# A change to a kernel

A Trainium2 kernel in raw Bass. Each change is traced through the code before it is run; then its result is given, and at the end why.

## The inputs

From the reference program:

~~~python
D_MODEL = 1024
BATCH = 1
SEQ = 512
DEPTH = 2
N_HEADS = 16
HEAD_DIM = 64
ATTN_WIDTH = N_HEADS * HEAD_DIM
DILATED_PATTERNS = ((128, 1), (512, 4), (2048, 16))
N_GROUPS = len(DILATED_PATTERNS)
FOX_Q_BLOCK = 128
ROT_DIM = HEAD_DIM // 4
ROPE_THETA = 500000.0
D_FF = -(-8 * D_MODEL // (3 * 256)) * 256
RMS_EPS = 1e-6
NEG_INF = -1e30
N_MIXERS = 2
N_A_LAYERS = (DEPTH + 1) // 2
N_B_LAYERS = DEPTH // 2
N_LRU = (DEPTH + 1) // 2
N_RET = DEPTH // 2
D_RNN = 3 * D_MODEL // 2
N_GATE_BLOCKS = 16
BLOCK_W = D_RNN // N_GATE_BLOCKS
CONV_W = 4
C_RG = 8.0
RET_HEADS = D_MODEL // 256
QK_HEAD = 256
V_HEAD = 2 * QK_HEAD
QK_DIM = RET_HEADS * QK_HEAD
V_DIM = RET_HEADS * V_HEAD
CHUNK = 128
ROPE_BASE = 10000.0
GN_EPS = 1e-5
_drawn_inputs = setup_inputs
def setup_inputs(seed=0):
    out = dict(first_inputs(seed))
    for name, value in second_inputs(seed + 1).items():
        if name != "x":
            out[name + "_2"] = value
    return out
def setup_inputs(seed=0):
    import zlib
    import numpy as np
    out = dict(_drawn_inputs(seed))
    spreads = {}
    factors = {'a_norm': 3.685, 'b_norm': 3.298, 'lru_b_a_2': 8.0, 'lru_b_x_2': 7.492}
    for name, (base, spread) in spreads.items():
        noise = np.random.default_rng([zlib.crc32(name.encode()), seed]).standard_normal(out[name].shape)
        drawn = base * np.exp(spread * noise) if base else spread * noise
        out[name] = __import__('jax').numpy.asarray(drawn.astype(out[name].dtype))
    for name, factor in factors.items():
        out[name] = (out[name] * factor).astype(out[name].dtype)
    return out
~~~

## The kernel

This version passes the check below. Parts that the changes do not touch are left out, as marked.

~~~python
from contextlib import ExitStack
import numpy as np
import concourse.bass as bass
from concourse import mybir
F32 = mybir.dt.float32
F32R = mybir.dt.float32r
ALU = mybir.AluOpType
ACT = mybir.ActivationFunctionType
AX = mybir.AxisListType
P = 128
T = 512
TB = T // P
# ... lines 13 to 15 left out
HD = 64
# ... lines 17 to 22 left out
RING = 5
UNIT = 8 * P
# ... lines 25 to 44 left out
def program(nc, ws, x, vec, cst, sel, turn_a, turn_r, decay, post1, out):
    with ExitStack() as ctx:
        def sem(name):
            return ctx.enter_context(nc.semaphore(name))
        top = [nc.sbuf_base + (-nc.sbuf_base) % 512]
        def sb(name, shape, dt=F32, at=None):
            size = int(np.prod(shape[1:])) * 4
            where = top[0] if at is None else at
            t = nc.alloc_sbuf_tensor_at(name, shape, dt, offset=where)
            if at is None:
                top[0] += size + (-size) % 32
            return t
        R = sb("R", [P, DT, T])
        operand_at = top[0]
        XH = sb("XH", [P, DT, T], F32R)
        XL = sb("XL", [P, DT, T], F32R)
        ring_at = top[0]
        WR = sb("WR", [P, RING, UNIT])
        WL = sb("WL", [P, RING, UNIT], F32R, at=ring_at)
        WH = sb("WH", [P, RING, UNIT], F32R)
# ... lines 65 to 68 left out
        squares_at = top[0]
# ... lines 70 to 73 left out
        arena = top[0]
# ... lines 75 to 125 left out
        B_OH = a("B_OH", [P, DT, T], F32R)
        scratch_at = a.at
        B_OL = a("B_OL", [P, DT, T], F32R)
# ... lines 129 to 141 left out
        B_Z, B_NC, B_1 = [sb(name, [NH, T], at=scratch_at + 4 * T * i) for i, name in enumerate(("B_Z", "B_NC", "B_1"))]
# ... lines 143 to 162 left out
        a.at = arena + (-arena) % 512 + 94 * 1024
# ... lines 164 to 182 left out
        R_T = [sb("R_T1", [P, 2, T], at=base_qk + 16384), sb("R_T2", [P, 2, T], at=base_qk + 16384 + 4096)]
        R_T0 = [sb("R_T3", [P, 2, T], at=base_qk - 24576), sb("R_T4", [P, 2, T], at=base_qk - 20480)]
        PS = ctx.enter_context(nc.psum_tensor("PS", [P, 8, 512], F32))
        ident = CST[:, IDENT:IDENT + P]
        ones = CST[:, ONES:ONES + P]
        landed = [sem(f"landed{i}") for i in range(RING)]
        hi_ready = sem("hi_ready")
        lo_ready = sem("lo_ready")
        unit_used = sem("unit_used")
# ... lines 192 to 264 left out
        def place(phase, ticks, first, last):
            for i, entries in enumerate(ticks):
                spot = (phase, first + i * (last + 1 - first) // len(ticks))
# ... lines 268 to 280 left out
        first = [("merge", 0, t, j) for t in range(4) for j in range(3)]
        place(4, [[("fetch", k) for k in range(3)]], 0, 0)
        place(4, [[first[k]] + ([("fetch", k + 2)] if 1 <= k < 10 else []) for k in range(12)], 1, 23)
        place(4, scored(3), 4, 21)
        place(5, scored(4), 0, 14)
        def last(kind, *rest):
# ... lines 287 to 289 left out
        place(5, [[last("scores", 0)], [last("scores", 1), last("turned", 0, 0)], [last("turned", 0, 1)],
                  [last("scores", 2)]], 17, 20)
        place(6, [[last("values", 0), last("turned", 1, 0)], [last("turned", 1, 1), last("scores", 3)],
                  [last("values", 1), last("turned", 2, 0), ("stats", 1)], [last("turned", 2, 1), ("weights", 1)],
                  [last("values", 2), last("turned", 3, 0)], [last("turned", 3, 1)],
                  [last("values", 3), ("turn", 1)], blended((0, 0), (0, 1)), blended((0, 2), (1, 0)),
                  blended((1, 1), (1, 2)), blended((2, 0)) + [("low", 0)], blended((2, 1), (2, 2)),
                  blended((3, 0)) + [("low", 1)], blended((3, 1), (3, 2)), [("low", 2)], [], [("low", 3)]], 1, 17)
# ... lines 298 to 306 left out
        FRONT, BEFORE, BANK = [], [], []
        n, owner, merges = 0, {}, 0
        for entry in ENTRIES:
            FRONT.append(n)
            if entry[0] in ("scores", "weights", "turn") or entry[:2] == ("merge", 1):
                mine = shared_banks(entry[0])
                if entry[0] == "merge":
                    mine, merges = (merges % 2,), merges + 1
                BANK.append(S_BANK + mine[0])
                BEFORE.append(max(owner.get(b, 0) for b in mine))
                n += 1
                for b in mine:
                    owner[b] = n
            else:
                BANK.append(None)
                BEFORE.append(0)
        FRONTS = n
        def turned(m, i):
            if m == 0:
                return {10: [0, 1], 11: [2, 3], 12: [4], 13: [5], 15: [6, 7]}.get(i, [])
            return {3: [0], 4: [1], 7: [2], 8: [3], 11: [4], 12: [5], 15: [6, 7]}.get(i, [])
        def first_bank(m, n):
            return 2 * n if m == 0 else 2 * (n % 2)
        def item(m, i):
            pair, segs = ITEMS_A[A_BODIES[m][1]][i]
            return pair, segs, A_ITEM0[m] + i
        def opens(m, i):
            return i == 0 or item(m, i - 1)[0] != item(m, i)[0]
        def closes(m, i):
            return i == len(ITEMS_A[A_BODIES[m][1]]) - 1 or item(m, i + 1)[0] != item(m, i)[0]
        PROJECTED = [("q", 0, 0), ("q", 0, 1), ("f", 0, 0), ("k", 0, 0), ("k", 0, 1)] + [("v", 0, j) for j in range(4)]
        for c in (1, 2, 3):
            PROJECTED += [(name, c, j) for name in "qk" for j in range(2)]
            if c == 2:
                PROJECTED += [("v", 1, j) for j in range(4)]
        L_ORDER = [("x", j, i) for j in range(3) for i in range(4)] + [("gates", 0, i) for i in range(2)]
        L_ORDER += [("g", 0, i) for i in range(4)] + [("gates", 1, i) for i in range(2)]
        L_ORDER += [("g", 1, i) for i in range(2)] + [("gates", 2, i) for i in range(2)]
        L_ORDER += [("g", 1, i) for i in range(2, 4)] + [("gates", 3, i) for i in range(2)]
        L_ORDER += [("g", 2, i) for i in range(4)]
        LO_ORDER = [0, 1, 2, 3, 6, 7, 8, 4, 5, 9, 10, 11]
        B_STEPS, B_ITEMS = 88, 4 * DT
        B_SPOT = {}
        def forget_ticks(lo, hi):
            ticks = []
            for i in range(lo, hi):
                ticks.append([entry for entry, there in (
                    (("norm", i - 1), 1 <= i <= B_ITEMS), (("scores", i), i < B_ITEMS),
                    (("gate", i // 4 + 1), i % 4 == 0 and 4 <= i < B_ITEMS - 4),
                    (("mask", i // 4 + 1), i % 4 == 2 and 4 <= i < B_ITEMS - 4),
                    (("values", i - 3), 3 <= i), (("turned", i - 2, 0), 2 <= i < B_ITEMS + 2)) if there])
                if 2 <= i < B_ITEMS + 2:
                    ticks.append([("turned", i - 2, 1)])
            return ticks
        def place_b(ticks, first, last):
            for i, entries in enumerate(ticks):
                B_SPOT.setdefault(first + i * (last + 1 - first) // len(ticks), []).extend(entries)
        place_b(forget_ticks(0, 24), 0, 64)
        place_b(forget_ticks(24, B_ITEMS + 3), 66, 86)
        def turned_first(entry):
            return {"norm": 0, "turned": 1, "scores": 2, "values": 3}.get(entry[0], 4)
        def values_first(entry):
            return 0 if entry[0] == "values" else 1
        B_TURNED = {7: [("q", 1, 0)], 8: [("q", 1, 1)], 15: [("k", 1, 0)], 16: [("k", 1, 1)],
                    23: [("q", 2, 0)], 24: [("q", 2, 1)], 31: [("k", 2, 0)], 32: [("k", 2, 1)],
                    55: [("q", 3, 0)], 56: [("q", 3, 1)], 63: [("k", 3, 0)], 64: [("k", 3, 1)]}
        def stat(m, kind, h, blocks):
            half, g = A_BODIES[m]
            row = 4 * (3 * half + g)
            if isinstance(blocks, slice):
                return A_ST[:, row + blocks.start:row + blocks.stop, 8 * kind + h]
            return A_ST[:, row + blocks, 8 * kind + h:8 * kind + h + 1]
        def rstd_col(g, b):
            return RB[:, T + 4 * g + b:T + 4 * g + b + 1]
        U = START
        PT0 = [0, 512, 896, 1152]
        rr_bn, gn_r, rv_done = sem("rr_bn"), sem("gn_r"), sem("rv_done")
        e_done, st_hi, sel_ready = sem("e_done"), sem("st_hi"), sem("sel_ready")
        gv_ready, fold_step = sem("gv_ready"), sem("fold_step")
        even_done, o_half, nl_step, pn_ready, rd_ready, gate_out = (
# ... lines 387 to 392 stand in the diff
        spread_ready, ms_ready, mg_step, w_diff, w_exp, w_ready = (
            sem("spread_ready"), sem("ms_ready"), sem("mg_step"), sem("w_diff"), sem("w_exp"), sem("w_ready"))
        def own_banks(h):
            return 4 * (h % 2)
        body_banks = own_banks
        def rows_of(w, cols):
            return [ws[w + i].rearrange("p (k c) -> p k c", k=2)[:, :, cols:cols + 256] for i in range(2)]
        def source(u):
            if u < U["AO"]:
                m, j = divmod(u, 12)
                half, g = A_BODIES[m]
                w = 12 * (2 * g + half)
                if j < 8:
                    return rows_of(w + 4 * (j // 4) + 2 * (j % 2), 256 * (j // 2 % 2))
                return [ws[w + j]]
            if u < U["F0"]:
                q = u - U["AO"]
                if q < 4:
                    return rows_of(U["AO"] + 4 * (q // 2), 256 * (q % 2))
                return [ws[U["AO"] + 4 * (q // 2 - 2) + 2 + q % 2]]
            if U["BF"] <= u < U["BO"]:
                name, c, j = PROJECTED[u - U["BF"]]
                if name == "f":
                    return [ws[U["BF"]]]
                if name == "v":
                    return [ws[U["B"] + 12 * c + 8 + j]]
                return rows_of(U["B"] + 12 * (c // 2) + (4 if name == "k" else 0) + 2 * j, 256 * (c % 2))
            if U["BO"] <= u < U["F1"]:
                i = u - U["BO"]
                if i >= 6:
                    return [ws[U["BO"] + 4 * (i - 6) + 3]]
                d, i = divmod(i, 3)
                if i == 2:
                    return [ws[U["BO"] + 4 * d + 2]]
                return rows_of(U["BO"] + 4 * d, 256 * i)
            if U["R"] <= u < U["R"] + 8:
                return [ws[U["R"] + (u - U["R"] + 4) % 8]]
            if U["LO"] <= u < U["R"]:
                return [ws[U["LO"] + LO_ORDER[u - U["LO"]]]]
            if U["L"] <= u < U["LO"]:
                name, j, i = L_ORDER[u - U["L"]]
                if name == "gates":
                    return [ws[U["LG"] + 2 * j + i]]
                return [ws[U["L"] + 8 * j + i + (4 if name == "g" else 0)]]
            return [ws[u]]
        def at_l(name, j, i):
            return U["L"] + L_ORDER.index((name, j, i))
        LANDED = []
        for u in range(UNITS):
            LANDED.append(16 * len(source(u)) + (LANDED[u - RING] if u >= RING else 0))
        block = ctx.enter_context(nc.Block())
        @block.sync
        def _(sp):
            def quarter(i):
                columns = slice(256 * i, 256 * i + 256)
                sp.dma_start(XTOK[:, :, columns], x.rearrange("(b p) d -> p b d", p=P)[:, :, columns])\
                    .then_inc(x_part[i], 16)
            sp.dma_start(CST[:, IDENT:IDENT + P], cst[:, IDENT:IDENT + P]).then_inc(consts_in, 16)
            quarter(0)
            for u in range(UNITS):
                if u == 1:
                    for i in range(1, 4):
                        quarter(i)
                if u == 3:
                    sp.dma_start(CST[:, ONES:NCST], cst[:, ONES:NCST]).then_inc(rest_in, 16)
                if u >= RING:
                    sp.wait_ge(unit_used, u - RING + 1)
                parts = source(u)
                for i, part in enumerate(parts):
                    slot = WR[:, u % RING, :]
                    if len(parts) == 2:
                        slot = slot[:, 512 * i:512 * i + 512].rearrange("p (k c) -> p k c", k=2)
                    sp.dma_start(slot, part).then_inc(landed[u % RING], 16)
            for tb in range(TB):
                for d in range(2):
                    w = slice(T * d, T * d + T)
                    sp.wait_ge(o_ready, 2 * tb + d + 1)
                    sp.dma_start(out[tb * P:(tb + 1) * P, w], OUT[:, tb, w]).then_inc(out_done, 16)
# ... lines 471 to 498 stand in the diff
                for j in range(kpairs):
                    unit(u + j, j, hi, lo, bank, j == 0, j == kpairs - 1, stationary, ready, free)
                    if between is not None and j in between:
                        between[j]()
            def statistics(s, bank, groups=()):
                pe.wait_ge(sq_sum, 7 * (s + 1) if s < 6 else 7 * s)
                mm = pe.matmul(PS[:, bank, :], ones, SQS[:, :], start=True, stop=True)
                for g in groups:
                    for b in range(TB):
                        mm = pe.matmul(PS[:, bank + 1, 4 * g + b:4 * g + b + 1], token_block(SQS[:, :], g, b),
                                       ones[:, 0:1], start=True, stop=True)
                mm.then_inc(stat_done, 1)
            def x_ready(v):
                def wait(k):
                    pe.wait_ge(x_hi, 8 * v + k + 1)
                    pe.wait_ge(x_lo, 8 * v + k + 1)
                return wait
            pe.wait_ge(consts_in, 16)
            def turn_x(ks):
                for k in ks:
                    if k % 2 == 0:
                        pe.wait_ge(x_part[k // 2], 16)
                    if k >= 6:
                        pe.wait_ge(r_done, k - 5)
                    for b in range(TB):
                        mm = pe.transpose(PS[:, 2 + k % 6, b * P:(b + 1) * P], XTOK[:, b, k * P:(k + 1) * P], ident)
                    mm.then_inc(x_turned, 1)
            turn_x(range(4))
            def weight_rows(s, kk, o, hi, lo, k, bank, first, last):
                cols = slice(256 * kk + o * P, 256 * kk + (o + 1) * P)
                pe.matmul(PS[:, bank + o, :], WH[:, s, cols], hi[:, k, :], start=first, stop=False)
                pe.matmul(PS[:, bank + o, :], WH[:, s, cols], lo[:, k, :], start=False, stop=False)
                return pe.matmul(PS[:, bank + o, :], WL[:, s, cols], hi[:, k, :], start=False, stop=last)
            def pair_unit(u, k0, hi, lo, bank, first, last, ready=None, every=2):
                pe.wait_ge(lo_ready, u + 1)
                for kk in range(4):
                    if ready is not None:
                        ready(k0 + kk)
                    for o in range(2):
                        mm = weight_rows(u % RING, kk, o, hi, lo, k0 + kk, bank, first and kk == 0, last and kk == 3)
                    if kk == 3:
                        mm.then_inc(unit_used, 1)
                    if kk % every == every - 1:
                        yield
            def value_unit(u, j, g, half, first, last):
                cols = WH[:, u % RING, :], WL[:, u % RING, :]
                for kk in range(2):
                    wh, wl = (c[:, kk * T:(kk + 1) * T] for c in cols)
                    for o in (2 * half, 2 * half + 1):
                        xh = token_block(XH[:, 2 * j + kk, :], g, o)
                        xl = token_block(XL[:, 2 * j + kk, :], g, o)
                        pe.matmul(PS[:, o, :], xh, wh, start=first and kk == 0, stop=False)
                        pe.matmul(PS[:, o, :], xh, wl, start=False, stop=False)
                        mm = pe.matmul(PS[:, o, :], xl, wh, start=False, stop=last and kk == 1)
                return mm
            def projected(m):
                u, g = U["A"] + 12 * m, A_BODIES[m][1]
                for n in range(4):
                    if m == 0 and n == 3:
                        pe.wait_ge(rb_var, 1)
                    elif m and n >= 2:
                        pe.wait_ge(rot_sh, 8 * m + 2 * n - 2)
                    elif m:
                        pe.wait_ge(v_ready, 4 * m - 2 + 2 * n)
                    elif n:
                        pe.wait_ge(r_done, DT)
                    for j in range(2):
                        yield from pair_unit(u + 2 * n + j, 4 * j, XH, XL, first_bank(m, n), j == 0, j == 1,
                                             None if m or n else x_ready(0))
                for j, half in ((0, 0), (1, 0), (0, 1), (1, 1), (2, 0), (2, 1), (3, 0), (3, 1)):
                    pe.wait_ge(lo_ready, u + 8 + j + 1)
                    if j == 0 and half:
                        pe.wait_ge(rot_sh, 8 * m + 8 if m else 4)
                    elif j == 0:
                        pe.wait_ge(rot_sh, 8 * m + 6 if m else 2)
                    mm = value_unit(u + 8 + j, j, g, half, j == 0, j == 3)
                    if half:
                        mm.then_inc(unit_used, 1)
                    elif j == 3:
                        mm.then_inc(v_half, 1)
                    yield
            def attend(e):
# ... lines 581 to 583 left out
                if kind == "scores":
# ... lines 585 to 589 left out
                    for qb, kbs, c in segs:
                        for h in range(2):
                            rows = slice(HD * h, HD * h + HD)
                            mm = pe.matmul(PS[:, bank + h, c:c + P * len(kbs)], A_Q[rows, m % 2, pair, qb * P:(qb + 1) * P],
                                           A_K[rows, m % 2, pair, kbs[0] * P:(kbs[-1] + 1) * P], start=True, stop=True)
                    mm.then_inc(front_done, 1)
                elif kind == "turned":
# ... lines 597 to 604 left out
                elif kind == "values":
# ... lines 606 to 610 left out
                    if opens(m, i) and 4 * m + pair:
                        pe.wait_ge(o_copied, 4 * m + pair)
                    for qb, kbs, c in segs:
                        for j, kb in enumerate(kbs):
                            for h in range(2):
                                col = HD * (2 * pair + h)
                                mm = pe.matmul(PS[HD * h:HD * h + HD, O_BANK, qb * P:(qb + 1) * P],
                                               A_V[:, kb, col:col + HD], A_PT[:, h, c + j * P:c + (j + 1) * P],
                                               start=j == 0, stop=j == len(kbs) - 1)
                    mm.then_inc(pv_done, 1)
                elif kind == "weights":
# ... lines 622 to 628 left out
                elif kind == "turn":
# ... lines 630 to 633 left out
                elif kind == "merge" and ENTRIES[e][1]:
# ... lines 635 to 664 left out
            for q in range(4):
# ... lines 666 to 671 left out
                for kk in range(2):
                    k = 2 * (q % 2) + kk
                    x_ready(1)(4 + k)
                    for o in range(4):
                        cols = slice(kk * T + o * P, kk * T + (o + 1) * P)
# ... lines 677 to 679 left out
                        pe.matmul(bank, WH[:, u % RING, cols], A_YH[:, k, :], start=k == 0, stop=False)
                        pe.matmul(bank, WH[:, u % RING, cols], A_YL[:, k, :], start=False, stop=False)
                        mm = pe.matmul(bank, WL[:, u % RING, cols], A_YH[:, k, :], start=False, stop=k == 3)
                        if kk == 1 and o == 3:
                            mm.then_inc(unit_used, 1)
# ... lines 685 to 691 left out
            def swiglu(layer, v, s):
                f, dn = U[f"F{layer}"], U[f"D{layer}"]
                first = 4 * layer
                for j in range(11):
# ... lines 696 to 698 left out
                    group(f + 4 * j, 4, XH, XL, first if j % 2 == 0 else 4 - first, ready=x_ready(v),
                          between=None if j else {3: lambda: statistics(s, 7 - first)},
                          free=variance_read(3, s + 1) if j == 1 else None)
# ... lines 702 to 705 left out
                for d in range(2):
                    if d:
                        pe.wait_ge(u_ready, 11 * layer + 11)
                    group(dn + 11 * d, 11, HH, HL, first if d else 4 - first, ready=hidden)
# ... lines 710 to 719 left out
            s = (u + 2) % RING
            for k in range(DT):
                cols = slice(k * P, (k + 1) * P)
                pe.matmul(PS[:, 6, :], WH[:, s, cols], XH[:, k, :], start=k == 0, stop=False)
                pe.matmul(PS[:, 6, :], WH[:, s, cols], XL[:, k, :], start=False, stop=False)
                mm = pe.matmul(PS[:, 6, :], WL[:, s, cols], XH[:, k, :], start=False, stop=k == DT - 1)
            mm.then_inc(unit_used, 1)
# ... lines 727 to 735 left out
            def forget_values(half, banks, steps):
                first = U["BF"] + PROJECTED.index(("v", half, 0))
                for j in range(4):
                    u = first + j
                    pe.wait_ge(lo_ready, u + 1)
                    for pair in range(2):
                        if j == 0 and half:
                            pe.wait_ge(bq_ready, 10 + 2 * pair)
                        for kk in range(2):
                            k = 2 * j + kk
                            for o in (2 * pair, 2 * pair + 1):
                                bank = PS[:, banks[o], :]
                                xh, xl = XH[:, k, o * P:(o + 1) * P], XL[:, k, o * P:(o + 1) * P]
                                wh, wl = (w[:, u % RING, kk * T:(kk + 1) * T] for w in (WH, WL))
                                pe.matmul(bank, xh, wh, start=k == 0, stop=False)
                                pe.matmul(bank, xh, wl, start=False, stop=False)
                                mm = pe.matmul(bank, xl, wh, start=False, stop=k == DT - 1)
                            if kk == 1 and pair == 0 and j == 3:
                                mm.then_inc(v_half, 1)
                            if kk == 1 and pair == 1:
                                mm.then_inc(unit_used, 1)
# ... lines 757 to 761 left out
            for j, _ in enumerate(forget_values(0, (0, 1, 6, 7), False)):
# ... lines 763 to 768 left out
            def forget_projected():
                for i, (name, c, j) in enumerate(PROJECTED[9:]):
# ... lines 771 to 780 left out
                    elif j == 0:
# ... lines 782 to 786 left out
                ready = x_ready(4)
                for d in range(2):
                    u = U["BO"] + 3 * d
                    for i in range(2):
# ... lines 791 to 794 left out
                        yield from pair_unit(u + i, 0, B_OH, B_OL, 2 * i, True, False, ready, every=1)
                    pe.wait_ge(lo_ready, u + 3)
                    for i in range(2):
                        for kk in range(2):
                            ready(4 + kk)
                            for o in range(2):
                                cols = slice(kk * T + 256 * i + o * P, kk * T + 256 * i + (o + 1) * P)
                                hi, lo = B_OH[:, 4 + kk, :], B_OL[:, 4 + kk, :]
                                bank, s = PS[:, 2 * i + o, :], (u + 2) % RING
                                pe.matmul(bank, WH[:, s, cols], hi, start=False, stop=False)
                                pe.matmul(bank, WH[:, s, cols], lo, start=False, stop=False)
                                mm = pe.matmul(bank, WL[:, s, cols], hi, start=False, stop=kk == 1)
                            if kk == 1 and i == 1:
                                mm.then_inc(unit_used, 1)
                            elif kk == 1:
                                mm.then_inc(o_half, 1)
                            yield
            def forget(entry):
                kind, n = entry[0], entry[1]
                p, qb = divmod(n, 4)
                if kind == "scores":
# ... lines 816 to 821 left out
                    for h in range(2):
                        rows = slice(HD * h, HD * h + HD)
                        mm = pe.matmul(PS[:, S_BANK + h, 0:P * (qb + 1)], B_Q[rows, tile, qb * P:(qb + 1) * P],
                                       B_K[rows, tile, 0:P * (qb + 1)], start=True, stop=True)
                    mm.then_inc(s_done, 1)
                elif kind == "turned":
# ... lines 828 to 835 left out
                elif kind == "values":
# ... lines 837 to 841 left out
                    for j in range(qb + 1):
                        for h in range(2):
                            col = HD * (2 * (p % 4) + h)
                            mm = pe.matmul(PS[HD * h:HD * h + HD, O_BANK, qb * P:(qb + 1) * P],
                                           B_V[:, p // 4, j, col:col + HD], B_PT[:, h, j * P:(j + 1) * P],
# ... lines 847 to 853 left out
            ready = x_ready(4)
            for d in range(2):
# ... lines 856 to 862 left out
                unit(u, 3, B_OH, B_OL, 0 if d else 4, True, True, True, ready)
# ... lines 864 to 869 left out
            def first_product(j):
                def free(o):
                    if j == 1 and o == 2:
                        pe.wait_ge(rb_var, 6)
                    if j == 2 and o == 0:
                        pe.wait_ge(xr_ready, 4)
                group(at_l("x", j, 0), 4, XH, XL, 4 * (j % 2), ready=None if j else x_ready(6),
                      between=None if j else {3: two_norms}, free=free)
# ... lines 878 to 885 left out
            def block_products(j):
# ... lines 887 to 892 left out
                for which in range(2):
                    u = at_l("gates", j, which)
                    s = u % RING
                    pe.wait_ge(lo_ready, u + 1)
                    for o in range(3):
# ... lines 898 to 900 left out
                        blocks = [(n, i) for n, (i, oo) in enumerate(GATE_BLOCKS) if oo == o]
                        for n, i in blocks:
                            cols = slice(n * P, (n + 1) * P)
                            b = PS[:, 4 + q % 4, :]
                            pe.matmul(b, WH[:, s, cols], CH[:, 3 * j + i, :], start=n == blocks[0][0], stop=False)
                            pe.matmul(b, WH[:, s, cols], CL[:, 3 * j + i, :], start=False, stop=False)
                            mm = pe.matmul(b, WL[:, s, cols], CH[:, 3 * j + i, :], start=False,
                                           stop=n == blocks[-1][0])
                        mm.then_inc(unit_used if o == 2 else gate_done, 1)
# ... lines 910 to 923 left out
            def by_tile(b, units, k0, hi, lo, bank, first, last):
                for i, u in enumerate(units):
                    if b == 0:
                        pe.wait_ge(lo_ready, u + 1)
                    for kk in range(2):
                        k = k0 + 2 * i + kk
                        xh, xl = stationary_x(hi, k, b), stationary_x(lo, k, b)
                        wh, wl = (w[:, u % RING, kk * T:(kk + 1) * T] for w in (WH, WL))
                        yield k
                        ends = last and i == len(units) - 1 and kk == 1
                        pe.matmul(PS[:, bank + b, :], xh, wh, start=first and i == 0 and kk == 0, stop=False)
                        pe.matmul(PS[:, bank + b, :], xh, wl, start=False, stop=False)
                        mm = pe.matmul(PS[:, bank + b, :], xl, wh, start=False, stop=ends)
                    if b == TB - 1:
                        mm.then_inc(unit_used, 1)
                    elif ends and hi is CH:
# ... lines 940 to 946 left out
            def gate_tile(b, units, k0, first, last):
                for k in by_tile(b, units, k0, XH, XL, 0, first, last):
# ... lines 949 to 984 left out
            def last_values(u, bank):
                s = u % RING
                pe.wait_ge(lo_ready, u + 1)
                for o in range(TB):
                    for kk in range(2):
                        xh, xl = stationary_x(XH, 6 + kk, o), stationary_x(XL, 6 + kk, o)
                        wh, wl = (w[:, s, kk * T:(kk + 1) * T] for w in (WH, WL))
                        pe.matmul(PS[:, bank + o, :], xh, wh, start=False, stop=False)
                        pe.matmul(PS[:, bank + o, :], xh, wl, start=False, stop=False)
                        mm = pe.matmul(PS[:, bank + o, :], xl, wh, start=False, stop=kk == 1)
                    if o < TB - 1:
                        mm.then_inc(rv_done, 1)
                mm.then_inc(unit_used, 1)
            for h in range(RH):
                u = U["R"] + 12 * h
                own, other = own_banks(h), 4 - own_banks(h)
                if h:
# ... lines 1002 to 1004 left out
                    group(u + 4, 4, XH, XL, other, stationary=False)
                    pe.wait_ge(rr_step, 4 * h + 4)
                else:
                    first_sums()
                    group(u + 4, 4, XH, XL, other, free=variance_read(2, 7))
# ... lines 1010 to 1043 left out
            group(U["RO"], 8, YH, YL, 0, stationary=False, ready=heads_ready,
# ... lines 1045 to 1048 left out
            for b in range(TB):
                for j in range(4, 8):
# ... lines 1051 to 1053 left out
                    for kk in range(2):
                        yh, yl = (y[:, 2 * j + kk, b * P:(b + 1) * P] for y in (YH, YL))
                        wh, wl = (w[:, u % RING, kk * T:(kk + 1) * T] for w in (WH, WL))
# ... lines 1057 to 1061 left out
        def _(act):
            halved = [0]
            def split(end):
                for u in range(halved[0], min(end, UNITS)):
                    s = u % RING
                    act.wait_ge(landed[s], LANDED[u])
                    nc.scalar.activation(WH[:, s, :], WR[:, s, :], ACT.Copy).then_inc(hi_ready, 1)
                halved[0] = max(halved[0], end)
            def build_x(v, version, gain, before, ks=range(DT)):
                for k in ks:
                    act.wait_ge(r_done, 8 * version + k + 1)
                    if k == ks[0]:
                        act.wait_ge(unit_used, before)
# ... lines 1075 to 1082 left out
            def attend(e):
                if ENTRIES[e][0] == "scores":
                    _, m, i = ENTRIES[e]
                    pair, segs, n = item(m, i)
                    for h in range(2):
                        act.wait_ge(nm_ready, 2 * n + h + 1)
                        for qb, kbs, c in segs:
                            w = slice(c, c + P * len(kbs))
# ... lines 1091 to 1094 left out
                elif ENTRIES[e][0] == "turned" and ENTRIES[e][3] == 1:
# ... lines 1096 to 1102 left out
                elif ENTRIES[e][0] == "values" and ENTRIES[e][1] == 5:
# ... lines 1104 to 1110 left out
                elif ENTRIES[e][0] == "weights":
                    act.wait_ge(w_diff, 2 * ENTRIES[e][1] + 2)
                    nc.scalar.activation(A_W, A_W, ACT.Exp).then_inc(w_exp, 1)
                elif ENTRIES[e] == ("turn", 0):
# ... lines 1115 to 1118 left out
                elif ENTRIES[e][0] == "fetch":
# ... lines 1120 to 1126 left out
                    for h in range(2):
                        act.dma_start(A_WB[k % 3][HD * h:HD * h + HD, :],
                                      weight_rows_out[row + h, :].partition_broadcast(HD)).then_inc(row_in[k % 3], 16)
                elif ENTRIES[e][0] == "turn":
                    act.wait_ge(front_done, FRONT[e] + 1)
                    nc.scalar.activation(A_WH[:, :], PS[:, BANK[e], :], ACT.Copy).then_inc(st_hi, 1)
                elif ENTRIES[e][0] == "low":
# ... lines 1134 to 1161 left out
            for m in range(6):
                u = U["A"] + 12 * m
                for i in range(24):
# ... lines 1165 to 1175 left out
                    if i >= 22:
# ... lines 1177 to 1181 left out
                        else:
                            act.wait_ge(unit_used, u + 12)
# ... lines 1184 to 1186 left out
                    if m == 5 and i == 22:
                        act.wait_ge(unit_used, u + 10)
# ... lines 1189 to 1192 left out
            for i in range(24):
                split(ao + (i // 4 if i < 16 else i // 2 - 4) + 4)
                if i == 5:
                    act.wait_ge(qk_ready, 48)
                    for g in range(3):
                        nc.scalar.activation(A_SEL[:, g, :].rearrange("p (h j) -> p h j", h=8),
                                             CST[:, IDENT + 32 * g:IDENT + 32 * g + 8].unsqueeze(2)
                                             .to_broadcast([P, 8, HD]), ACT.Copy).then_inc(sel_ready, 1)
# ... lines 1201 to 1240 left out
            def forget_values(half, banks, pair):
# ... lines 1242 to 1244 left out
                else:
                    act.wait_ge(unit_used, bf + PROJECTED.index(("v", half, 3)) + 1)
# ... lines 1247 to 1249 left out
            def forget(entry):
# ... lines 1251 to 1258 left out
                elif kind == "gate":
                    gate(n)
                elif kind == "turned" and entry[2] == 1:
# ... lines 1262 to 1266 left out
                elif kind == "values" and qb == 3:
# ... lines 1268 to 1284 left out
            for k in range(DT):
# ... lines 1286 to 1288 left out
                if k == 0:
                    act.wait_ge(unit_used, U["F1"] + 44)
# ... lines 1291 to 1314 left out
            def gate_sigmoids(j, first=0, last=6):
                for which, (dst, bias) in enumerate(((L_R[j % 2], "b_a"), (L_I[j % 2], "b_x"))):
                    for o in range(3):
                        q = 3 * which + o
                        if not first <= q < last:
                            continue
                        if o == 2:
                            act.wait_ge(unit_used, at_l("gates", j, which) + 1)
# ... lines 1323 to 1416 left out
            act.wait_ge(unit_used, U["LO"] + 9)
# ... lines 1418 to 1424 left out
            def mixed_normal(b):
                if b < TB - 1:
                    act.wait_ge(lo_done, b + 1)
                else:
                    act.wait_ge(unit_used, U["LO"] + 12)
# ... lines 1430 to 1475 left out
            for h in range(RH):
# ... lines 1477 to 1482 left out
                if h:
                    outputs_high(h - 1)
                    split(u + 12)
                    act.wait_ge(unit_used, u + 8)
# ... lines 1487 to 1502 left out
                for b in range(TB):
                    if b < TB - 1:
                        act.wait_ge(rv_done, 3 * h + b + 1)
                    else:
                        act.wait_ge(unit_used, u + 12)
# ... lines 1508 to 1525 left out
            for d in range(2):
                if d == 0:
                    act.wait_ge(unit_used, U["RO"] + 8)
# ... lines 1529 to 1540 left out
        def _(pool):
            def squares(s, src, ready, i=None, before=None):
                i = s if i is None else i
                before = 8 * i if before is None else before
                for k in range(DT):
                    ready(k)
# ... lines 1547 to 1620 left out
            for g in range(B_STEPS):
                for entry in B_SPOT.get(g, ()):
# ... lines 1623 to 1630 left out
                    elif entry[0] == "mask":
# ... lines 1632 to 1652 left out
            for h in range(RH):
                for j in range(4):
# ... lines 1655 to 1658 left out
                    pairs = R_T if h else R_T0
                    nc.gpsimd.tensor_tensor(R_QK[:, j, :], pairs[0][:, i, :], pairs[1][:, 1 - i, :],
                                            ALU.subtract if i == 0 else ALU.add).then_inc(rr_ready, 1)
        @block.vector
        def _(dve):
            tt, stt, ts = nc.vector.tensor_tensor, nc.vector.scalar_tensor_tensor, nc.vector.tensor_scalar
            lowered = [0]
            def split(end):
                for u in range(lowered[0], min(end, UNITS)):
                    s = u % RING
                    dve.wait_ge(hi_ready, u + 1)
                    tt(WL[:, s, :], WR[:, s, :], WH[:, s, :].bitcast(F32), ALU.subtract).then_inc(lo_ready, 1)
# ... lines 1671 to 1687 left out
            def add_out(v, gain, end, unit_step, late=False, banks=(0, 4)):
                for d in range(2):
# ... lines 1690 to 1693 left out
                    dve.wait_ge(unit_used, end[d])
# ... lines 1695 to 1757 left out
            def attend(e):
                kind, bank = ENTRIES[e][0], BANK[e]
                if kind == "scores":
# ... lines 1761 to 1764 left out
                    blocks = slice(segs[0][0], segs[-1][0] + 1)
                    for h in range(2):
                        for qb, kbs, c in segs:
                            w = slice(c, c + P * len(kbs))
                            x = nc.vector.tensor_tensor_reduce(A_P[:, n % 2, h, w], PS[:, bank + h, w], mask(kbs),
                                                               HD ** -0.5, 3 * MASKED, ALU.add, ALU.max,
# ... lines 1771 to 1779 left out
                elif kind == "turned":
# ... lines 1781 to 1788 left out
                elif kind == "values":
# ... lines 1790 to 1798 left out
                elif kind == "stats":
# ... lines 1800 to 1807 left out
                elif kind == "weights":
# ... lines 1809 to 1814 left out
                elif kind == "turn" and ENTRIES[e][1] == 0:
                    dve.wait_ge(front_done, FRONT[e] + 1)
                    nc.vector.tensor_copy(A_WROW[:, :], PS[:, bank, :]).then_inc(front_used, 1)
                elif kind == "turn":
# ... lines 1819 to 1821 left out
                elif kind == "merge" and ENTRIES[e][1] == 0:
# ... lines 1823 to 1826 left out
                elif kind == "merge":
# ... lines 1828 to 1831 left out
                elif kind == "low":
                    y_low(ENTRIES[e][1])
            def turn(m, n):
                r = 8 * m + n
                dve.wait_ge(unit_used, U["A"] + 12 * m + 2 * (n // 2) + 2)
# ... lines 1837 to 1874 left out
            for i in range(24):
# ... lines 1876 to 1878 left out
                if i % 4 == 3 and i < 16:
                    q = i // 4
                    dve.wait_ge(unit_used, ao + q + 1)
# ... lines 1882 to 1885 left out
            for d in range(2):
                split(ao + 8 + 2 * d + 2)
                dve.wait_ge(unit_used, ao + 6 + 2 * d)
# ... lines 1889 to 1893 left out
            def swiglu(layer, s):
                f, dn = U[f"F{layer}"], U[f"D{layer}"]
                first = 4 * layer
                split(f + 8)
                variance(s, 7 - first)
                rstd(s)
                rb2 = RB[:, 0:T].unsqueeze(1).to_broadcast([P, 2, T])
                def low(j):
# ... lines 1902 to 1904 left out
                for j in range(11):
                    n = 11 * layer + j
                    bank = first if j % 2 == 0 else 4 - first
                    u = f + 4 * j
                    if j:
                        split(u + 6)
                        low(j - 1)
                    split(u + 8)
                    dve.wait_ge(unit_used, u + 4)
# ... lines 1914 to 1919 left out
                low(10)
# ... lines 1921 to 1927 left out
            def scaled(name, c, i):
                first = bf + PROJECTED.index((name, c, 1)) + 1
                dve.wait_ge(unit_used, first)
# ... lines 1931 to 1933 left out
            dve.wait_ge(unit_used, bf + 3)
# ... lines 1935 to 1973 left out
            def forget(entry):
# ... lines 1975 to 1979 left out
                elif kind == "scores":
# ... lines 1981 to 1983 left out
                    diag = slice(qb * P, (qb + 1) * P)
                    for h in range(2):
                        slot, bank, mx = 2 * (p % 2) + h, S_BANK + h, B_MX[:, n % 2, h, :]
                        if qb:
                            w = slice(0, qb * P)
                            ttr(B_P[:, n % 3, h, w], PS[:, bank, w], B_CB[:, slot, w], HD ** -0.5, 3 * MASKED,
                                ALU.add, ALU.max, mx[:, 1:2])
                        x = ttr(B_P[:, n % 3, h, diag], PS[:, bank, diag], B_DG[:, slot, diag], HD ** -0.5, 3 * MASKED,
# ... lines 1992 to 2003 left out
                elif kind == "turned" and entry[2] == 0:
# ... lines 2005 to 2008 left out
                elif kind == "values" and qb == 3:
# ... lines 2010 to 2012 left out
            for g in range(B_STEPS):
# ... lines 2014 to 2018 left out
                if g in (73, 75, 85, 87):
                    q = (g - 73) // 12 * 2 + (g - 73) // 2 % 2
                    if q % 2:
                        dve.wait_ge(unit_used, bo + 3 * (q // 2) + 3)
# ... lines 2023 to 2027 left out
            for d in range(2):
                split(bo + 8 + 2 * d + 2)
                dve.wait_ge(unit_used, bo + 7 + d)
# ... lines 2031 to 2041 left out
            for d in range(2):
                split(dn + (26 if d else 15))
                dve.wait_ge(unit_used, dn + 11 * (d + 1))
# ... lines 2045 to 2082 left out
            def first_inputs(j):
                dve.wait_ge(unit_used, at_l("x", j, 3) + 1)
# ... lines 2085 to 2101 left out
            def out_inputs(j):
                dve.wait_ge(unit_used, at_l("g", j, 3) + 1)
# ... lines 2104 to 2107 left out
            def gated_inputs(j):
                tiles, i = slice(3 * j, 3 * j + 3), L_I[j % 2]
                dve.wait_ge(unit_used, at_l("gates", j, 1) + 1)
# ... lines 2111 to 2128 left out
            def outputs(j):
                tiles = slice(4 * j, 4 * j + 4)
# ... lines 2131 to 2196 left out
            def mixed_added(b):
                cols = slice(b * P, (b + 1) * P)
# ... lines 2199 to 2201 left out
                for k in range(DT):
                    c = VEC["post0"] + k
                    stt(R[:, k, cols], PS[:, b + 4 * (k // 4), (k % 4) * P:(k % 4 + 1) * P], VC[:, c:c + 1],
                        R[:, k, cols], ALU.mult, ALU.add).then_inc(lo_added, 1)
            def tile_low(b):
                cols = slice(b * P, (b + 1) * P)
                for k in range(DT):
                    c = VEC["pre1"] + k
                    dve.wait_ge(xt_hi, 8 * b + k + 1)
                    stt(XL[:, k, cols], R[:, k, cols], VC[:, c:c + 1], XH[:, k, cols].bitcast(F32),
                        ALU.mult, ALU.subtract).then_inc(xt_lo, 1)
            def tile_sums(b):
                dve.wait_ge(tile_sq, b + 1)
                for i, w in enumerate((512, 256)):
# ... lines 2216 to 2258 left out
            for h in range(RH):
                u = U["R"] + 12 * h
                own, other = own_banks(h), 4 - own_banks(h)
                def turned_in(turned, banks):
                    for pair in range(2):
                        if pair:
                            dve.wait_ge(rr_ready, 4 * h + 2)
                        elif h:
                            dve.wait_ge(yt_done, 4 * h)
                        pos = slice(banks + 2 * pair, banks + 2 * pair + 2)
# ... lines 2269 to 2275 left out
                if h:
# ... lines 2277 to 2279 left out
                    dve.wait_ge(unit_used, u + 4)
# ... lines 2281 to 2283 left out
                else:
# ... lines 2285 to 2287 left out
                    dve.wait_ge(unit_used, u + 8)
# ... lines 2289 to 2332 left out
            for b in range(TB):
# ... lines 2334 to 2342 left out
                for d in range(2):
                    w = slice(T * d, T * d + T)
# ... lines 2345 to 2347 left out
def rotary_tables():
# ... lines 2349 to 2352 left out
    cos, sin = np.ones((2, HD, T), f32), np.zeros((2, HD, T), f32)
# ... lines 2354 to 2376 left out
def kernel(**inputs):
# ... lines 2378 to 2391 left out
    for j in range(4):
        for which, name in enumerate(("lru_w_a_2", "lru_w_x_2")):
# ... lines 2394 to 2396 left out
            for n, (i, o) in enumerate(GATE_BLOCKS):
# ... lines 2398 to 2422 left out
    arrays = {"ws": ws, "x": v["x"][0], "vec": vec, "cst": constant_table(),
              "sel": np.repeat(np.eye(NH, dtype=f32), HD, axis=1), "turn_a": turn_a, "turn_r": turn_r,
# ... lines 2425 to 2433 left out
~~~

## The check

Each version is built for the chip and then run in the instruction-level simulator with its race detector on. The run must end, and the outputs must be finite and agree with the reference within bounds. A version can fail by a data race, a semaphore race, a deadlock, NaN or inf, wrong values, a read of memory that it has not written, or a refusal by the build. The simulator fills memory that was never written with NaN and refuses most reads of bytes that still belong to an earlier tile. The race detector takes semaphore waits and drains, with what follows from them, as order. Queue order serves between TensorE's matmuls and transposes, except in the row-tile case below; on another engine it does not order a compute instruction's write after an earlier compute instruction's read, whatever the distance. It also counts as data races, when nothing orders them, two engines on one PSUM bank and 32-partition quadrant, reads included; two matmuls from different row tiles of one tiling mode into one bank and quadrant; and two Pool instructions in which different Q7 cores both read or both write the same 16 partitions, the cores being counted from each operand's start partition. A wait on an engine's compute instruction covers its earlier compute instructions. Most reads of SBUF or PSUM bytes last written under another tensor's name are refused, padding included.

## Change 1, to the kernel above

~~~diff
--- before.py
+++ after.py
@@ -387,6 +387,7 @@
             sem("even_done"), sem("o_half"), sem("nl_step"), sem("pn_ready"), sem("rd_ready"), sem("gate_out"))
         gate_in = [sem(f"gate_in{i}") for i in range(2)]
         rows_out, weighted = sem("rows_out"), sem("weighted")
+        rows_done = sem("rows_done")
         row_in = [sem(f"row_in{i}") for i in range(3)]
         front_done, front_used, v_half, r_part = sem("front_done"), sem("front_used"), sem("v_half"), sem("r_part")
         z_step, gate_done, sq_gain, fin_done = sem("z_step"), sem("gate_done"), sem("sq_gain"), sem("fin_done")
@@ -471,28 +472,35 @@
             sp.wait_ge(out_done, 32 * TB)
         @block.tensor
         def _(pe):
+            UPPER, LOWER = slice(0, HD), slice(HD, P)
+            split_units = [0]
             def unit(u, kpair, hi, lo, bank, first, last, stationary, ready=None, free=None):
-                s = u % RING
+                s, t = u % RING, split_units[0]
+                split_units[0] += 1
                 pe.wait_ge(lo_ready, u + 1)
-                for kk in range(2):
-                    k = 2 * kpair + kk
-                    if ready is not None:
-                        ready(k)
-                    for o in range(4):
-                        if free is not None and first and kk == 0:
-                            free(o)
-                        if stationary:
-                            cols = slice(kk * T + o * P, kk * T + (o + 1) * P)
-                            pairs = [(WH[:, s, cols], hi[:, k, :]), (WH[:, s, cols], lo[:, k, :]),
-                                     (WL[:, s, cols], hi[:, k, :])]
-                        else:
-                            cols = slice(kk * T, (kk + 1) * T)
-                            xh, xl = stationary_x(hi, k, o), stationary_x(lo, k, o)
-                            pairs = [(xh, WH[:, s, cols]), (xh, WL[:, s, cols]), (xl, WH[:, s, cols])]
-                        for i, (l, r) in enumerate(pairs):
-                            mm = pe.matmul(PS[:, bank + o, :], l, r, start=first and kk == 0 and i == 0,
-                                           stop=last and kk == 1 and i == 2)
-                mm.then_inc(unit_used, 1)
+                for n, (top, low) in enumerate(((0, 2), (1, 3), (2, 0), (3, 1))):
+                    if free is not None and first and n < 2:
+                        free(top)
+                        free(low)
+                    if n == 1 and t:
+                        pe.wait_ge(unit_used, u)
+                    elif n != 1 and 3 * t + (n + 1) // 2:
+                        pe.wait_ge(rows_done, 3 * t + (n + 1) // 2)
+                    for kk in range(2):
+                        k = 2 * kpair + kk
+                        if ready is not None and n == 0:
+                            ready(k)
+                        for i in range(3):
+                            for rows, o in ((UPPER, top), (LOWER, low)):
+                                if stationary:
+                                    l = (WH, WH, WL)[i][rows, s, kk * T + o * P:kk * T + (o + 1) * P]
+                                    r = (hi, lo, hi)[i][rows, k, :]
+                                else:
+                                    l = (hi, hi, lo)[i][rows, k, o * P:(o + 1) * P]
+                                    r = (WH, WL, WH)[i][rows, s, kk * T:(kk + 1) * T]
+                                mm = pe.matmul(PS[:, bank + o, :], l, r, start=first and n < 2 and kk == 0 and i == 0,
+                                               stop=last and n >= 2 and kk == 1 and i == 2)
+                    mm.then_inc(unit_used if n == 3 else rows_done, 1)
             def stationary_x(t, k, o):
                 return t[:, k, o * P:(o + 1) * P]
             def group(u, kpairs, hi, lo, bank, stationary=True, ready=None, between=None, free=None):
~~~

### Trace

1. Hunks in order.
   - Hunk 1 adds one semaphore, `rows_done`.
   - Hunk 2 rewrites `unit`. The contraction is cut into `UPPER` (partitions 0-63) and `LOWER` (64-127). Four phases n pair banks (0,2), (1,3), (2,0), (3,1), as (upper's bank, lower's bank). A Python counter `split_units` supplies t. There are new PE waits on `rows_done` and `unit_used`, and the calls of `ready` and `free` move. WH, WL, hi, lo and PS keep their names and shapes.

2. Coverage of the sums. Does each bank get both halves once?
   - Bank 0 gets upper in phase 0 and lower in phase 2.
   - Bank 2 gets lower in phase 0 and upper in phase 2.
   - Bank 1 gets upper in phase 1 and lower in phase 3.
   - Bank 3 gets lower in phase 1 and upper in phase 3.
   - Each half carries i = 0..2 with (WH,hi), (WH,lo), (WL,hi) when stationary, and (hi,WH), (hi,WL), (lo,WH) otherwise. These are the same three products as the removed lists. Column slices `kk * T + o * P` and `o * P` match the old ones, so the value is the old one up to summation order.

3. Start flags. `start=first and n < 2 and kk == 0 and i == 0` fires once on each of banks 0, 2 (phase 0) and 1, 3 (phase 1). The PSUM page of the Trainium skill says such a start clears the whole bank's written bits over the quadrants written. A second start in phase 2 or 3 would lose the first half's sum, but `n < 2` excludes that. `stop` falls in phases 2 and 3, where each bank's last matmul lies.

4. Row tiles inside one unit. Within a phase the upper and lower streams use different banks, and neighbouring phases 0/1, 1/2 and 2/3 share none. Phase 2 reverses the tiles on banks 0 and 2, so it must follow phase 0. For t = 0, n = 2 the wait is 3·0 + 3//2 = 1, and the first `rows_done` increment is phase 0's. For n = 3 the wait is 0 + 4//2 = 2, which is phase 1's. Does the increment, placed on the last LOWER matmul, cover the UPPER stream? A wait on an engine's compute instruction covers its earlier compute instructions, and the TensorE page states that MATMULs complete in order even when packed. Both are covered.

5. Across units.
   - For t = 1, n = 0 the wait is `rows_done` ≥ 3, the third increment being phase 2 of unit t = 0. Phase 2 put lower on bank 0 and upper on bank 2, and phase 0 now puts upper on 0 and lower on 2, so the wait is the needed one.
   - Phase 3's banks 3 and 1 are next touched by phase 1, which waits `unit_used` ≥ u.
   - A middle trip, t = 50: n = 0 waits 150 = 3·50, n = 2 waits 151, n = 3 waits 152. Increments come only from n = 0, 1, 2, three per call, so the counts fit on the last trip too.
   - The t = 0 skips have no earlier half-row unit behind them.

6. Could `pe.wait_ge(unit_used, u)` never be met? It needs u increments queued earlier on PE, i.e. every unit before u finished.
   - Inside a group, unit u + j follows u + j - 1, whose phase 3 increments `unit_used`.
   - At the BO tail, DVE waits `bo + 3 * (q // 2) + 3` and then `bo + 7 + d`, so units bo..bo+5 are consumed before the single `unit(u, 3, ...)` calls.
   - In L, `L_ORDER` loads the three x groups first, and `first_product` uses `at_l("x", j, 0)` in that sequence.
   - In R, head 0's `group(u + 4, ...)` follows `first_sums()`. Its body is not shown, but DVE's `unit_used` ≥ u + 8 in that branch fits four units consumed before it.
   - `by_tile` increments at its last tile, in unit order.
   No printed use inverts the order.

7. Is the wait a semaphore race? `rows_done` and `unit_used` are raised only by PE, in program order, so no different increment can meet a threshold. Nothing clears them.

8. `ready` only in phase 0. Phase 0 calls it for kk = 0 and 1 before the matmuls of that k. Phases 1-3 read the same k later on the same queue, and a wait on PE stands for what follows it. `x_ready` waits both hi and lo of the tile. Nothing reads an unbuilt tile.

9. `free` now runs as free(0), free(2), then free(1), free(3).
   - In `first_product`, j = 1, `o == 2` waits rb_var 6 before phase 0 writes bank 6. Bank 7 comes in phase 1, still behind it.
   - For j = 2, `o == 0` waits before bank 0.
   - Can free(2) before all matmuls deadlock? rb_var comes from `two_norms`, issued during group j = 0, so it does not need this unit.
   - In swiglu, `variance_read(3, ...)` belongs to j = 1, and its statistics were issued in j = 0. Its body is left out, but each o is called before its bank's first write.

10. Against other TensorE work. `attend` and `forget` scores also use 64-row tiles, in S_BANK + h. Those results are read by DVE before reuse, so the waits that free a bank for later units order the half-row writes by way of that read. Full 128-row matmuls such as `statistics` and `last_values` are not tiles of the 64-row mode. `last_values` accumulates with start=False onto a bank that earlier units opened. If those units go through `unit` (the lines are left out), full-row writes follow half-row ones in queue order. The stated conflict is between row tiles of one mode, and this pair is not that. A small doubt remains.

11. Weight slot release. `unit_used` now sits on phase 3's last matmul, after every read of WH and WL slot s, including UPPER reads. SP's reload `unit_used >= u - RING + 1` stays valid, and consumers that wait on `unit_used` see all four banks finished.

12. Operand legality. Both matmul operands share the same `rows`, starting at 0 or 64 with K = 64. The TensorE page asks that the tile row match the operands' start partition, and it does. The output still starts at partition 0, 512 fp32, one bank. The existing scores matmuls already slice rows at 64. With one extra semaphore, the total cannot be counted from the printed lines.

13. Weighing. No fault was found on the printed lines. The riskiest new access is phase 1's write of banks 1 and 3, from row tiles opposite to those of the previous unit's phase 3. `pe.wait_ge(unit_used, u)` closes it, as `pe.wait_ge(rows_done, 3 * t + (n + 1) // 2)` closes banks 0 and 2. The remaining doubt is the mixing of full-row and half-row accumulation in the left-out retention lines. The forecast is a pass.

Verdict before the run: it passes the check (chance of passing: 80 in 100).

### Result

The version passed the check. It also gave the right result on a Trainium2 chip.

## Why change 1 passed

A near version failed with a data race:

~~~text
PsumBankConflict: PSUM bank conflict (core 0): PE WRITE(PS) and the earlier PE WRITE(PS) both use PSUM bank 1, partitions 0-31, and nothing orders them: the earlier instruction is PE instruction #2687 and engine PE is only synchronized with PE instructions through #2637. PSUM collision: two Tensor Engine matmuls from different row tiles (stationary operands at SBUF partitions 64 and 0, tiling mode 64x128) write the same PSUM bank quadrant (partitions 0-127 and 0-127) without ordering. The PE array runs different row tiles of one tiling mode concurrently; on trn2 this is NRT error 1004 (PSUM_COLLISION) at 4 or more fp32 columns per matmul and silently wrong sums at 1-2 columns.
[cut]
~~~

From that version to this one:

~~~diff
--- before.py
+++ after.py
@@ -388,4 +388,5 @@
         gate_in = [sem(f"gate_in{i}") for i in range(2)]
         rows_out, weighted = sem("rows_out"), sem("weighted")
+        rows_done = sem("rows_done")
         row_in = [sem(f"row_in{i}") for i in range(3)]
         front_done, front_used, v_half, r_part = sem("front_done"), sem("front_used"), sem("v_half"), sem("r_part")
@@ -472,31 +473,33 @@
         @block.tensor
         def _(pe):
-            UPPER, LOWER = slice(0, 64), slice(64, P)
+            UPPER, LOWER = slice(0, HD), slice(HD, P)
+            split_units = [0]
             def unit(u, kpair, hi, lo, bank, first, last, stationary, ready=None, free=None):
-                s = u % RING
+                s, t = u % RING, split_units[0]
+                split_units[0] += 1
                 pe.wait_ge(lo_ready, u + 1)
-                for kk in range(2):
-                    k = 2 * kpair + kk
-                    if ready is not None:
-                        ready(k)
-                    for i in range(3):
-                        for upper, lower in ((0, 1), (2, 3), (1, 0), (3, 2)):
-                            for rows, o in ((UPPER, upper), (LOWER, lower)):
-                                opens = first and kk == 0 and i == 0 and (upper, lower) in ((0, 1), (2, 3))
-                                if free is not None and opens:
-                                    free(o)
+                for n, (top, low) in enumerate(((0, 2), (1, 3), (2, 0), (3, 1))):
+                    if free is not None and first and n < 2:
+                        free(top)
+                        free(low)
+                    if n == 1 and t:
+                        pe.wait_ge(unit_used, u)
+                    elif n != 1 and 3 * t + (n + 1) // 2:
+                        pe.wait_ge(rows_done, 3 * t + (n + 1) // 2)
+                    for kk in range(2):
+                        k = 2 * kpair + kk
+                        if ready is not None and n == 0:
+                            ready(k)
+                        for i in range(3):
+                            for rows, o in ((UPPER, top), (LOWER, low)):
                                 if stationary:
-                                    cols = slice(kk * T + o * P, kk * T + (o + 1) * P)
-                                    w = WL if i == 2 else WH
-                                    x = lo if i == 1 else hi
-                                    l, r = w[rows, s, cols], x[rows, k, :]
+                                    l = (WH, WH, WL)[i][rows, s, kk * T + o * P:kk * T + (o + 1) * P]
+                                    r = (hi, lo, hi)[i][rows, k, :]
                                 else:
-                                    x = lo if i == 2 else hi
-                                    w = WL if i == 1 else WH
-                                    l = x[rows, k, o * P:(o + 1) * P]
-                                    r = w[rows, s, kk * T:(kk + 1) * T]
-                                mm = pe.matmul(PS[:, bank + o, :], l, r, start=opens, skip_group_check=True,
-                                               stop=last and kk == 1 and i == 2 and (upper, lower) in ((1, 0), (3, 2)))
-                mm.then_inc(unit_used, 1)
+                                    l = (hi, hi, lo)[i][rows, k, o * P:(o + 1) * P]
+                                    r = (WH, WL, WH)[i][rows, s, kk * T:(kk + 1) * T]
+                                mm = pe.matmul(PS[:, bank + o, :], l, r, start=first and n < 2 and kk == 0 and i == 0,
+                                               stop=last and n >= 2 and kk == 1 and i == 2)
+                    mm.then_inc(unit_used if n == 3 else rows_done, 1)
             def stationary_x(t, k, o):
                 return t[:, k, o * P:(o + 1) * P]
~~~

The easiest break is two row tiles meeting in one bank. `unit` now splits the contraction into `UPPER` (partitions 0-63) and `LOWER` (64-127), and each bank receives both.

Within a phase the two use different banks, as do neighbouring phases of a unit. Phase 2 reverses phase 0's tiles on banks 0 and 2 behind `rows_done` at 3t + 1. Phase 3 does so on banks 1 and 3 behind 3t + 2. In the next unit, phase 0 waits for the previous phase 2, and phase 1 waits through `pe.wait_ge(unit_used, u)` for the previous phase 3. Each increment sits on a phase's last matmul, so it covers the earlier ones.

The near version ran (0,1), (2,3), (1,0), (3,2) with no wait between the pairs. `LOWER` wrote bank 1 in the first pair and `UPPER` wrote it in the third. The message reports bank 1 and stationary operands at partitions 64 and 0; this is likely that pair, though it does not name the source lines.

The rule comes from the check and the message, and the skill's PSUM page agrees: row tiles of one mode must not write one bank quadrant unordered.

Sums survive because `start` needs `n < 2`, so the second half adds.

The trace in hindsight. Steps 4 and 5 decided it: they followed every tile reversal between phases of `unit` to its wait, and the recounts hold (phase 2 at 1, phase 3 at 2, the next phase 0 at 3; for t = 50, 150, 151 and 152). Step 6 relied on hidden lines for the unit order, step 10 on hidden waits that free the score banks, and step 9 on the hidden `variance_read`. Steps 10 and 13 left open the mixing of full-row and half-row accumulation, and step 12 the semaphore total. The simulator pass settles these for the checker; the right result on the chip shows no harm in that run.

To carry over. When a TensorE contraction is split into row tiles of one tiling mode that accumulate into the same banks, list for each bank every switch from one row tile to the other, across loop boundaries too, and find a semaphore wait or an explicit drain for each.
